# A change to a kernel

A Trainium2 kernel in raw Bass. Each change is traced through the code before it is run; then its result is given, and at the end why.

## The inputs

From the reference program:

~~~python
D_MODEL = 1024
BATCH = 1
SEQ = 256
DEPTH = 2
DEC_BATCH = 8
DEC_SEQ = 8
PAST_LEN = 256
PAGE_SIZE = 128
N_EVEN = (DEPTH + 1) // 2
N_ODD = DEPTH // 2
H_A = 4
DK_A = 128
DV_A = 128
CONV_A = 4
CHUNK_A = 64
QKV_A = H_A * (2 * DK_A + DV_A)
D_B = 512
CONV_B = 3
IN_EVEN = QKV_A + H_A * DV_A + 2 * H_A + 3 * D_B
CAT_EVEN = H_A * DV_A + D_B
H_C = 16
HD_C = 64
BRANCHES = ((128, 1), (512, 4), (2048, 16))
WINDOW_MAX = 2048
BAND_BLK = 128
N_GROUPS = 4
E_PER_GROUP = 8
TOP_K_IN_GROUP = 2
D_EXPERT = 256
EPS = 1e-6
kernel_name = 'hybrid_deltanet_shortconv_dilatedattn_hmoe_step'
~~~

The reference program's inputs, by name, type and shape:

~~~text
x_prompt: float32 [1, 256, 1024]
x_sample: float32 [8, 8, 1024]
state_a_ssm: float32 [1, 8, 4, 128, 128]
state_a_conv: float32 [1, 8, 3, 1536]
state_b_conv: float32 [1, 8, 2, 512]
cache_c_k: float32 [1, 8, 256, 16, 64]
cache_c_v: float32 [1, 8, 256, 16, 64]
c_prompt: float32 [1, 1024]
c_sample: float32 [8, 1024]
w_ada: float32 [2, 1024, 6144]
b_ada: float32 [2, 6144]
norm1: float32 [2, 1024]
norm2: float32 [2, 1024]
norm_f: float32 [1024]
w_in_even: float32 [1, 1024, 3592]
conv_a_w: float32 [1, 4, 1536]
a_log: float32 [1, 4]
dt_bias: float32 [1, 4]
o_gain_a: float32 [1, 128]
conv_b_w: float32 [1, 3, 512]
w_out_even: float32 [1, 1024, 1024]
w_qkv_odd: float32 [1, 1024, 3072]
w_out_odd: float32 [1, 1024, 1024]
w_router_group: float32 [2, 1024, 4]
b_router_group: float32 [2, 4]
w_router_expert: float32 [2, 1024, 32]
b_router_expert: float32 [2, 32]
w_exp_gate: float32 [2, 4, 8, 1024, 256]
w_exp_up: float32 [2, 4, 8, 1024, 256]
w_exp_down: float32 [2, 4, 8, 256, 1024]
~~~

## The kernel

This version passes the check below. Parts that the changes do not touch are left out, as marked.

~~~python
from contextlib import ExitStack
import numpy as np
import concourse.bass as bass
from concourse import mybir
F32 = mybir.dt.float32
F32R = mybir.dt.float32r
I32 = mybir.dt.int32
ALU = mybir.AluOpType
ACT = mybir.ActivationFunctionType
AX = mybir.AxisListType
P = 128
D = 1024
C = D // P
NP_, NS, NB = 256, 64, 8
LS = NS // NB
T = NP_ + NS
TT = [(0, 128), (128, 128), (256, 64)]
NCOND = 1 + NB
CG = 32
NCG = P // CG
H = 4
# ... lines 22 to 26 left out
NG, NE, DE = 4, 8, 256
# ... lines 28 to 32 left out
NBANK = 8
# ... lines 34 to 75 left out
def trunk_program(nc, I, O):
# ... lines 77 to 86 left out
    with ExitStack() as ctx:
# ... lines 88 to 94 left out
        with nc.sbuf_tensor("hT", [P, C, T], F32) as hT, nc.sbuf_tensor("scratch", [P, C, T], F32) as scratch:
# ... lines 96 to 101 left out
        mod = sb("mod", [P, 2, 6, C, NCOND])
        gainA = sb("gainA", [P, C, NCOND])
        cols = sb("cols", [P, C, 26])
        condT = sb("condT", [P, C, CG])
# ... lines 106 to 108 left out
        flag = sb("flag", [1, 1], I32)
        gates = sb("gates", [P, 3, 2 * NG * NE])
# ... lines 111 to 114 left out
        with nc.sbuf_tensor("arena", [P, ARENA], F32) as arena:
            pass
        BEFORE_PARTS = 11648
        with ExitStack() as split_parts:
            def part(name, shape, dt=F32R):
# ... lines 120 to 150 left out
        AT_AT = 12 * EW + 12 * T + 4 * T + 4 * EW + 4 * T + 4 * T + 8 * T + 12 * P
# ... lines 152 to 168 left out
        KQ_AT = 12 * EW + 12 * T + 4 * T + 4 * EW + 4 * T
        kq = arena[:, KQ_AT:KQ_AT + H * NB * CG].rearrange("p (h b w) -> p h b w", h=H, b=NB)
        GAM_AT = AT_AT - 12 * P
        kqs = arena[:, GAM_AT:GAM_AT + NB * P]
        kST, oS = [arena[:, GAM_AT + 1024 + 256 * i:GAM_AT + 1280 + 256 * i].rearrange("p (h x) -> p h x", h=H) for i in range(2)]
        ue = [arena[0:NS, x:x + D].rearrange("p (b v) -> p b v", b=NB) for x in (AT_AT, GAM_AT)]
# ... lines 175 to 182 left out
        colsO = sb("colsO", [P, 1])
        wab = sb("wab", [P, C, 8])
        dtb = sb("dtb", [P, 2, 4])
# ... lines 186 to 195 left out
        def squares(x, h):
# ... lines 197 to 202 left out
        stg = tiny[:, 0:12 * 27]
# ... lines 204 to 212 left out
        qz = A1["qz"].rearrange("p (b c w) -> p b c w", b=NB, c=C)
# ... lines 214 to 232 left out
        rt = tiny[:, :]
        ytok = arena[:, 0:3 * D].rearrange("p (t d) -> p t d", t=3)
        rank = arena[:, 27600:27600 + 96].rearrange("p (t e) -> p t e", t=3)
        chosen = arena[:, 27700:27700 + 96].rearrange("p (t e) -> p t e", t=3)
# ... lines 237 to 241 left out
        banks = ctx.enter_context(nc.psum_tensor("bank", [P, NBANK * 512], F32))
        bank = [banks[:, 512 * i:512 * i + 512] for i in range(NBANK)]
        tile_of, cursor = {}, 0
# ... lines 245 to 257 left out
        def tiles(name, n):
            tile_of[name] = len(bank_at)
            for _ in range(n):
                place()
        schedule = {"head": [], "mixer0": [], "mixer1": []}
        readers = {}
        LEVELS = [(s, [0, 1, 2] if s <= 4 else [0, 1]) for s in (2, 4, 8, 16, 32, 64)]
        def fills(part, step, *read_by, wide=False):
            nonlocal cursor
            schedule[part].append(("pe", step))
            if wide and cursor % NBANK == NBANK - 1:
                cursor += 1
            k = place()
            tile_of[step] = k
            readers[k] = list(read_by)
            if wide:
                wide_tiles.add(k)
                readers[place(counted=False)] = list(read_by)
        def makes(part, who, *steps):
            schedule[part] += [(who, step) for step in steps]
# ... lines 278 to 282 left out
        def ada_turn(part, l, u):
            fills(part, ("turn", l, u), ("dve", ("mod", l, u)))
            makes(part, "dve", ("mod", l, u))
        def ada_pairs(l, a, b):
            return [(l, u) for u in range(a, b, 2)]
        SPLIT_UNITS = [7, 12]
        def plan_head():
# ... lines 290 to 315 stand in the diff
        def plan_mixer0():
            M = "mixer0"
# ... lines 318 to 357 left out
            for m in range(22):
# ... lines 359 to 394 left out
                if m == 21:
                    makes(M, "dve", ("qd",))
# ... lines 397 to 407 stand in the diff
                fill()
# ... lines 409 to 411 left out
                for t in ts:
# ... lines 413 to 465 left out
        def plan_mixer1():
            M = "mixer1"
            for b in range(NB + 1):
                now, last = b < NB, b >= 1
# ... lines 470 to 480 left out
                if last:
                    fills(M, ("turn", 1, HEAD_UNITS + 2 * b - 2), ("dve", ("mod", 1, HEAD_UNITS + 2 * b - 2)))
                    fills(M, ("O", b - 1), ("act", ("aout", b - 1)))
                    fills(M, ("Os", b - 1), ("dve", ("son", b - 1)))
                if now:
                    fills(M, ("Ss", b), ("dve", ("smax", b)))
                if last:
                    fills(M, ("OT", b - 1), ("dve", ("sout", b - 1)))
                if now:
                    makes(M, "act", ("kt", b, 0))
# ... lines 491 to 500 stand in the diff
                if now:
                    makes(M, "act", ("row", 1, HEAD_UNITS + 2 * b))
                if last:
                    makes(M, "act", ("aout", b - 1))
# ... lines 505 to 512 stand in the diff
        def align_out():
            nonlocal cursor
            while cursor % NBANK != 6:
                cursor += 1
        newest_at = []
        plan_head()
        tile_of["norm01"], tile_of["nbc01"] = tile_of["stats",], tile_of["nbc",]
        for l in range(2):
            if l == 0:
                plan_mixer0()
            else:
                tiles("nbc11", 1)
                tiles("busy11", 1)
                tiles("qkv", 24)
                tiles("ktok", 6)
                tiles("vtok", 6)
                plan_mixer1()
            if l == 0:
                tile_of["out0"] = tile_of["oh", 0]
                for m in range(EARLY_OUT, C):
# ... lines 533 to 550 stand in the diff
                tiles("norm12", 1)
                tiles("nbc12", 1)
                tiles("lg1", 1)
                tiles("rt1", 1)
                tiles("ht1", 6)
                tiles("rk1", 1)
            newest_at.append(list(newest))
        bank_full = [sem(f"bank_full{i}") for i in range(NBANK)]
        def B(k):
            return bank[bank_at[k]]
# ... lines 561 to 564 left out
        def full(eng, k):
            eng.wait_ge(bank_full[bank_at[k]], turn_at[k])
# ... lines 567 to 581 left out
        slot_of, load_no, before = {}, {}, {}
# ... lines 583 to 591 left out
        for n in range(nunit):
            for l in range(2):
                if unit_of[f"moe{l}"] <= n < unit_of[f"moe{l}"] + 96:
                    p = n - unit_of[f"moe{l}"]
                    turn = [cycle[(spot + j) % len(cycle)] for j in range(0, len(cycle), 2)]
# ... lines 597 to 609 left out
        def ada_unit(l, u):
            pair = (l, u - u % 2)
            if pair in REST_PAIRS:
                return unit_of["ada_rest"] + 2 * REST_PAIRS.index(pair) + u % 2
            if pair in MID_PAIRS:
                return unit_of["ada_mid"] + 2 * MID_PAIRS.index(pair) + u % 2
            if l == 0:
                return unit_of["ada0"] + u
            n = u - HEAD_UNITS
            return unit_of["attend"] + 4 * (n // 2) + 1 + n % 2
# ... lines 620 to 631 left out
        def need_unit(pe, n):
            pe.wait_ge(unit_loaded[slot_of[n]], 16 * load_no[n])
        def slot(n, width=256):
            return place_of(n).rearrange("p (c n) -> p c n", n=width)
# ... lines 636 to 638 left out
        ld_x, ld_small, ld_router1 = sem("ld_x"), sem("ld_small"), sem("ld_router1")
# ... lines 640 to 647 left out
        def normed(tag):
            return [(f"xn{tag}", 0), f"rs{tag}"] + [(f"xn{tag}", c) for c in range(1, 4)] + \
                ([("lo", 1, 0)] if tag == "11" else []) + [(f"xn{tag}", c) for c in range(4, C)]
        DVE_ORDER = []
        for step in steps_of("head", "dve"):
            DVE_ORDER += ["root01"] if step == ("root",) else normed("01") if step == ("stats",) else [step]
        for l in range(2):
            DVE_ORDER += ["gain11", "root11"] + normed("11") if l else ["gain01", ("lo", 0, 0), ("lo", 0, 1)]
            for c in range(C):
                DVE_ORDER += [("hl", l, c)] + ([("lo", 1, 1)] if l == 1 and c == 2 else [])
            DVE_ORDER += [("lo", l, 2)]
            if l == 0:
                DVE_ORDER += steps_of("mixer0", "dve")
            else:
                DVE_ORDER += [("lo", 1, n) for n in range(NH, 24)] + [("vt", i) for i in range(6)]
                DVE_ORDER += steps_of("mixer1", "dve")
# ... lines 664 to 673 stand in the diff
            for c in range(C):
                order += [("hh", l, c)] + ([(f"hp{l}1", c + 4)] if c + 4 < C else []) + \
                         ([("hi", l, 1)] if l == 1 and c == 2 else [])
            return order + [("hi", l, 2)]
        ACT_ORDER = []
        for step in steps_of("head", "act"):
            ACT_ORDER += [("sq01", c) for c in range(C)] if step == ("squares",) else ["std01"] if step == ("stats",) else [step]
        for l in range(2):
            ACT_ORDER += (["std11"] if l else []) + first_chunks(l)
            if l == 0:
                ACT_ORDER += steps_of("mixer0", "act")
            else:
                for m in range(24):
                    ACT_ORDER += [("qkv", m)] + ([("hi", 1, m + NH)] if m + NH < 24 else [])
# ... lines 688 to 697 stand in the diff
        made = {"dve": 0, "act": 0, "pool": 0}
        def after(eng, who, name):
            s, order = ORDER[who]
            eng.wait_ge(s, order[name] + 1)
        def result(who, name, ins):
            s, order = ORDER[who]
            assert order[name] == made[who], (who, name, order[name], made[who])
            made[who] += 1
            ins.then_inc(s, 1)
# ... lines 707 to 726 left out
        def claim(pe, k):
            for x in (k, k + 1) if k in wide_tiles else (k,):
                if former[x] is not None:
                    for who, name in readers[former[x]]:
                        after(pe, who, name)
# ... lines 732 to 734 left out
        more = [{k: sem(f"more{l}_{k}") for k in PASS + ("next",) + tuple(f"twin{i}" for i in range(NX))} for l in range(2)]
# ... lines 736 to 743 left out
                unit_tile[ada_unit(l, u)] = tile_of["row", l, u // 2 * 2]
# ... lines 745 to 777 left out
        gate_v = I["w_exp_gate"].rearrange("l g e (p c) f -> (l g e) p (c f)", p=P)
        up_v = I["w_exp_up"].rearrange("l g e (p c) f -> (l g e) p (c f)", p=P)
# ... lines 780 to 785 stand in the diff
            n = unit_of[f"moe{l}"] + 2 * twin_at(k, j)
# ... lines 787 to 798 left out
        def load_router(eng, l, s):
            for dst, src in ((wr[l][:, :, 0:4], I["w_router_group"][l].rearrange("(c p) n -> p c n", p=P)),
                             (wr[l][:, :, 4:36], I["w_router_expert"][l].rearrange("(c p) n -> p c n", p=P)),
                             (br[l][:, 0:4], I["b_router_group"][l:l + 1].to_broadcast([P, 4])),
                             (br[l][:, 4:36], I["b_router_expert"][l:l + 1].to_broadcast([P, 32]))):
                eng.dma_start(dst, src).then_inc(s, 16)
# ... lines 805 to 830 left out
        def _(sp):
            def load(n, src, width=256):
                wait_slot(sp, n)
                sp.dma_start(slot(n, width), src).then_inc(unit_loaded[slot_of[n]], 16)
# ... lines 835 to 862 left out
            for dst, src in ((rowsM0[0:2], I["norm1"]), (rowsM0[2:4], I["norm2"]),
                             (rowsM0[4:5], I["norm_f"].rearrange("(a d) -> a d", a=1)),
                             (rowsM0[5:17], I["b_ada"].rearrange("l (j d) -> (l j) d", d=D)),
                             (rowsM0[17:18], I["c_prompt"]), (rowsM0[18:26], I["c_sample"])):
                sp.dma_start(dst, src).then_inc(ld_rowsM, 16)
# ... lines 868 to 892 stand in the diff
                load_experts(l, 0 if l else 2, 3 * PAIRS)
# ... lines 894 to 900 left out
        def _(pool):
            pool_steps = [0]
            def link(ins):
                pool_steps[0] += 1
                ins.then_inc(pstep, 1)
                pool.wait_ge(pstep, pool_steps[0])
            def norm_samples(tag):
                l, j = int(tag[0]), 0 if tag[1] == "1" else 3
                hs, xs = [x[:, :, NP_:T].rearrange("p c (b t) -> p c b t", b=NB) for x in (hT, xT)]
                of_token = rstd[:, NP_:T].rearrange("p (b t) -> p b t", b=NB).unsqueeze(1).to_broadcast([P, C, NB, LS])
                of_row = gainA[:, :, 1:NCOND].unsqueeze(3).to_broadcast([P, C, NB, LS])
                if tag == "01":
                    after(pool, "dve", f"rs{tag}")
# ... lines 914 to 920 stand in the diff
                    after(pool, "dve", f"rs{tag}")
                    link(pool.tensor_tensor(hs, hs, of_token, ALU.mult))
                result("pool", f"hs{tag}", pool.tensor_tensor(
                    hs, hs, mod[:, l, j, :, 1:NCOND].unsqueeze(3).to_broadcast([P, C, NB, LS]), ALU.add))
            pool.memset(ext[:, :, 0:HIST], 0.0)
            pool.memset(bx[:, :, 0:HIST], 0.0)
            after(pool, "dve", ("cols", 2))
# ... lines 928 to 932 left out
            for m in range(4):
# ... lines 934 to 939 stand in the diff
                    .then_inc(zeroed, 16)
# ... lines 941 to 989 left out
            full(pool, tile_of["kq",])
# ... lines 991 to 1018 left out
            pool.dma_start(A1["msk"], I["amasks"][:, 0:NACONST]).then_inc(ld_amask, 16)
# ... lines 1020 to 1050 left out
        def _(pe):
# ... lines 1052 to 1095 left out
            def project_out(l, rhs):
# ... lines 1097 to 1099 left out
                    else:
                        project_chunk(f"out{l}", m, out_tile(l, m), rhs)
# ... lines 1102 to 1117 stand in the diff
                if half:
                    need_unit(pe, u)
                    claim(pe, k)
                for c in range(4 * half, 4 * half + 4):
                    ins = pe.matmul(B(k)[:, 0:T], slot(u)[:, c, P * (m % 2):P * (m % 2) + P], rhs(c),
                                    start=(half == 1 and c == 4), stop=(half == 0 and c == 3))
                if not half:
                    filled(ins, k)
            def keep_warm(k, n):
                for _ in range(n):
                    pe.matmul(B(k)[:, P:P + T], K("ident"), const[:, 0:T], start=True, stop=True)
# ... lines 1129 to 1143 left out
            def ada_step(what, l, u):
                k = tile_of[what, l, u]
                claim(pe, k)
                if what == "turn":
                    after(pe, "act", ("row", l, u))
                    for i in range(4):
                        ins = pe.matmul(B(k)[:, NCOND * i:NCOND * i + NCOND], modrow(l, u)[:, P * i:P * i + P],
# ... lines 1151 to 1162 stand in the diff
                    k = tile_of[(what, *i)]
                    if what == "cols":
# ... lines 1165 to 1185 left out
            def mixer0():
# ... lines 1187 to 1197 left out
                for what, *i in steps_of("mixer0", "pe"):
# ... lines 1199 to 1205 left out
                    elif what == "ab":
                        pe.wait_ge(ld_small, 16 * NSMALL)
# ... lines 1208 to 1277 left out
                        transposes(k, [((n * h, n * h + n), XT[0:n, t, h, 0:n]) for h in range(H)])
                    elif what == "P":
# ... lines 1280 to 1285 stand in the diff
                        four(k, n, lambda h: PB[0:n, t, h, 0:n], lambda h: XT[0:n, t, h, 0:n])
                    elif what == "XP":
                        four(k, n, lambda h: XT[0:n, t, h, 0:n], lambda h: PB[0:n, t, h, 0:n])
                    elif what == "u":
                        after(pe, "dve", ("r", t) if t else ("xt", 64, 0))
                        claim(pe, k)
# ... lines 1292 to 1351 left out
            def mixer1():
# ... lines 1353 to 1360 left out
                for what, *i in steps_of("mixer1", "pe"):
# ... lines 1362 to 1404 left out
                    elif what == "Ss":
# ... lines 1406 to 1409 left out
                        for c in range(C):
                            strip = slice(CG * (c % NCG), CG * (c % NCG) + CG)
# ... lines 1412 to 1439 left out
            def router(l):
# ... lines 1441 to 1443 left out
                claim(pe, k)
                for c in range(C):
                    after(pe, "act", (f"hp{l}2", c))
                    pe.matmul(B(k)[0:36, 0:NP_], wr[l][:, c, :], hT[:, c, 0:NP_], start=(c == 0), stop=(c == C - 1))
                after(pe, "pool", f"hs{l}2")
# ... lines 1449 to 1458 stand in the diff
                for t in range(3):
                    ins = pe.transpose(B(k)[:, 36 * t:36 * t + 36], logits[:, P * t:P * t + P], I_(36))
                filled(ins, k)
                for i in range(6):
                    a, n = TT[i // 2]
                    k = tile_of[f"ht{l}"] + i
                    claim(pe, k)
# ... lines 1466 to 1471 left out
                                ins = pe.matmul(B(k)[r, P * j:P * j + P], src, I_(P), start=True, stop=True)
# ... lines 1473 to 1479 stand in the diff
                after(pe, "dve", f"chosen{l}")
                claim(pe, k)
                for t, (a, n) in enumerate(TT):
                    for t2 in range(t + 1):
                        n2 = TT[t2][1]
                        m = K("one", n2).to_broadcast([n2, n]) if t2 < t else K("upto", n)[:, 0:n]
                        for r in copies(n):
                            pe.matmul(B(k)[r, 32 * t:32 * t + 32], m, chosen[0:n2, t2, :], start=(t2 == 0), stop=(t2 == t))
                for t, (a, n) in enumerate(TT):
# ... lines 1489 to 1497 stand in the diff
                def gather(q, j):
                    if q or j >= 2:
                        pe.wait_ge(moe["odd" if j % 2 else "even"], 2 * QUADS * l + 2 * q + j // 2)
# ... lines 1501 to 1543 left out
                def turn(k):
# ... lines 1545 to 1644 left out
            def expert_pass(S, l, i):
# ... lines 1646 to 1691 left out
                def turn(k):
# ... lines 1693 to 1758 left out
            head()
            for l in range(2):
                norm(f"{l}1")
                if l == 0:
                    mixer0()
                else:
# ... lines 1765 to 1771 stand in the diff
                experts(l)
# ... lines 1773 to 1776 left out
        def sequences(flat):
            return flat[:, EP:EW].rearrange("p (b e) -> p b e", b=NB)[:, :, 0:LS]
        @block.scalar
        def _(act):
            steps = [0]
            def link(ins):
                steps[0] += 1
                ins.then_inc(astep, 1)
                act.wait_ge(astep, steps[0])
            act.dma_start(const[:, :], I["masks"]).then_inc(ld_const, 16)
            for t, (a, n) in enumerate(TT):
                src = I["x_prompt"][0, a:a + n] if t < 2 else I["x_sample"].rearrange("b t d -> (b t) d")
                act.dma_start(xload[0:n, t, :], src).then_inc(ld_x, 16)
            for dst, src in ((rowsA0[0:24], I["state_a_conv"][0].rearrange("b j n -> (b j) n")),
                             (rowsA0[24:28], I["conv_a_w"][0]),
# ... lines 1792 to 1804 stand in the diff
                if tag == "12":
                    after(act, "pool", "mixer1")
                act.activation(spare[:, :], K("one"), ACT.Sqrt)
                for c in range(C):
                    after(act, "dve", {"01": ("x", c), "02": ("xo0", c), "12": ("xo1", c)}[tag])
                    result("act", (f"sq{tag}", c), act.activation(scratch[:, c, :], xT[:, c, :], ACT.Square))
# ... lines 1811 to 1817 left out
            def norm_apply(tag):
                if tag == "02":
                    after(act, "pool", "mixer0")
                l, j = int(tag[0]), 0 if tag[1] == "1" else 3
                def shifted(c):
                    after(act, "dve", (f"xn{tag}", c))
                    result("act", (f"hp{tag}", c), act.activation(
                        hT[:, c, 0:NP_], scratch[:, c, 0:NP_], ACT.Identity,
# ... lines 1826 to 1837 stand in the diff
                    split_half(l, 1)
# ... lines 1839 to 1845 stand in the diff
                        shifted(c + 4)
# ... lines 1847 to 1856 left out
            def ada_row(l, u):
                k = tile_of["row", l, u]
                full(act, k)
                if (l, u) in TURN_BEFORE:
                    full(act, tile_of[("turn", *TURN_BEFORE[l, u])])
                result("act", ("row", l, u), copy(modrow(l, u), B(k)[:, :]))
            def mixer0():
# ... lines 1864 to 1867 left out
                for what, *i in steps_of("mixer0", "act"):
# ... lines 1869 to 1898 left out
                    elif what == "cv":
                        v, = i
                        after(act, "dve", ("conv", v))
                        acc = convacc[:, v % 2, :]
# ... lines 1903 to 1931 left out
                        k = tile_of["kq",]
# ... lines 1933 to 1948 left out
                        k = tile_of["P", i[0], t]
# ... lines 1950 to 1969 left out
            def mixer1():
# ... lines 1971 to 2049 left out
            def last_squares(S, l, i, added):
                act.activation(spare[:, :], K("one"), ACT.Sqrt)
                for m in range(C):
                    act.wait_ge(S["added"], added + m + 1)
                    act.activation(scratch[:, m, :], xT[:, m, :], ACT.Square).then_inc(S["squared"], 1)
                    if l == 1:
                        act.activation(yT[:, m, :], xT[:, m, :], ACT.Copy, scale=cols[:, m, 4:5]).then_inc(S["scaled"], 1)
# ... lines 2057 to 2083 left out
            def experts(l):
# ... lines 2085 to 2087 left out
                result("act", f"lg{l}", copy(logits[:, T:], B(k)[0:36, NP_:T]))
                for i in range(6):
                    k = tile_of[f"ht{l}"] + i
                    full(act, k)
                    result("act", (f"ht{l}", i), copy(token_part(htokh[:, :, :], i), by_eighth(B(k)[:, :])))
                after(act, "dve", f"rm{l}")
                result("act", f"re{l}", act.activation(rt[:, 60:72], rt[:, 48:60], ACT.Exp))
# ... lines 2095 to 2102 stand in the diff
                with act.If(v >= 1):
                    with act.Fori(0, PASSES - 1) as i:
                        expert_pass(more[l], l, i)
            for what, *i in steps_of("head", "act"):
                if what == "cond":
                    after(act, "dve", ("cols", 0))
                    result("act", ("cond",), act.activation(condT[:, :, 0:NCOND], cols[:, :, 17:26], ACT.Silu))
# ... lines 2110 to 2139 left out
        def _(dve):
            steps = [0]
            def link(ins):
                steps[0] += 1
                ins.then_inc(vstep, 1)
                dve.wait_ge(vstep, steps[0])
# ... lines 2146 to 2165 left out
            def norm_stats(tag):
                k = tile_of[f"nbc{tag}"]
                full(dve, k)
                for c in range(C):
                    result("dve", (f"xn{tag}", c), mul(scratch[:, c, 0:NP_], xT[:, c, 0:NP_], B(k)[:, 0:NP_]))
                    if tag == "11" and c == 3:
                        split_half(1, 0)
                    if c == 0:
                        result("dve", f"rs{tag}", dve.tensor_copy(rstd[:, NP_:T], B(k)[:, NP_:T]))
# ... lines 2175 to 2202 left out
            def mod_step(l, u):
                k = tile_of["turn", l, u]
                full(dve, k)
                j, c0 = u // 4, 2 * (u % 4)
                bias = cols[:, c0:c0 + 4, 5 + 6 * l + j:6 + 6 * l + j].to_broadcast([P, 4, NCOND])
                result("dve", ("mod", l, u), add(mod[:, l, j, c0:c0 + 4, :],
                                                 B(k)[:, 0:4 * NCOND].rearrange("p (c n) -> p c n", c=4), bias))
            def mixer0():
# ... lines 2211 to 2217 left out
                for what, *i in steps_of("mixer0", "dve"):
# ... lines 2219 to 2226 left out
                    elif what == "gab":
# ... lines 2228 to 2230 left out
                        dve.wait_ge(ld_small, 16 * NSMALL)
# ... lines 2232 to 2332 left out
                    elif what == "xt1":
                        after(dve, "dve", ("at", t))
                        link(mul(XT[0:n, t, :, 0:n], AT[0:n, t, :, 0:n], level(1, n)))
                        result("dve", step, dve.tensor_tensor(
                            XT[0:n, t, :, 0:n], K("ident", n)[:, 0:n].unsqueeze(1).to_broadcast([n, H, n]),
# ... lines 2338 to 2340 left out
                        full(dve, k)
                        result("dve", step, mul(qkg[0:n, t, :, 0:n], system(k, n), gam[0:n, t, :, 0:n]))
# ... lines 2343 to 2348 stand in the diff
                        full(dve, k)
                        if not last_level(i[0], t):
# ... lines 2351 to 2353 left out
                    elif what == "xi":
# ... lines 2355 to 2406 left out
                    elif what == "on":
# ... lines 2408 to 2412 left out
                        hs = slice(2 * i[0], 2 * i[0] + 2)
# ... lines 2414 to 2421 left out
            def mixer1():
# ... lines 2423 to 2437 left out
                        k = tile_of["S", n]
# ... lines 2439 to 2476 left out
            def router(l):
                k = tile_of[f"rt{l}"]
                lg = small[:, :, 0:36]
# ... lines 2480 to 2508 left out
                link(stt(el, oh1, NEG, el, ALU.mult, ALU.add))
                link(first_of(oh2, el, m2, tmp8, topv, 8))
                result("dve", f"rt2{l}", dve.tensor_tensor(rt[:, 300:303], m2, m1, ALU.subtract))
                both = v3(320, 8)
                link(add(both, oh1, oh2))
                for t in range(3):
# ... lines 2515 to 2522 stand in the diff
                full(dve, k)
                stt(rank, B(k)[:, 0:96].rearrange("p (t n) -> p t n", t=3), 1000.0, chosen, ALU.add, ALU.mult)
                result("dve", f"rank{l}", dve.tensor_reduce(rt[0:1, 30:31], B(k)[0:1, 96:128], AX.X, ALU.max))
                after(dve, "dve", f"rank{l}")
                link(dve.tensor_scalar(rank, rank, -1001.0, None, ALU.add))
            def low_part(l, i):
                after(dve, "act", (f"ht{l}", i))
                k = tile_of[f"ht{l}"] + i
                rows, low = (slice(0, P), htokl) if i < 4 else (slice(NS, P), htokh)
                result("dve", (f"hk{l}", i), dve.tensor_tensor(
                    token_part(low[rows], i), by_eighth(B(k)[rows, :]),
                    token_part(htokh[rows], i).bitcast(F32), ALU.subtract))
            def router_gates(l):
                oh1, oh2 = [rt[:, x:x + 24].rearrange("p (t n) -> p t n", t=3) for x in (248, 272)]
# ... lines 2537 to 2544 stand in the diff
                link(stt(number, oh2, float(T), number, ALU.mult, ALU.add))
                for t in range(3):
                    mul(gates[:, t, NG * NE:].rearrange("p (g e) -> p g e", g=NG),
                        number[:, t, :].unsqueeze(1).to_broadcast([P, NG, NE]), b3(onehot[:, t, :], NE))
                psum_, r_, w1, w2 = rt[:, 18:21], rt[:, 303:306], rt[:, 24:27], rt[:, 27:30]
                link(dve.tensor_reduce(psum_, rt[:, 60:72].rearrange("p (t n) -> p t n", t=3), AX.X, ALU.add))
# ... lines 2551 to 2577 left out
            def first_pass(l):
# ... lines 2579 to 2600 left out
                def add_fold(t):
# ... lines 2602 to 2609 left out
                    part = tiny[:, :].rearrange("p (c b t) -> p c b t", c=C, b=NB)
# ... lines 2611 to 2650 left out
            def expert_pass(S, l, i):
# ... lines 2652 to 2678 left out
                for q in range(QUADS):
                    for h in range(2):
# ... lines 2681 to 2683 left out
                        stt(hid.rearrange("p (f x) -> p x f", f=2), sg.rearrange("p (x f) -> p x f", f=2), gslot[:, k:k + 1],
                            bank[0][:, 256:512].rearrange("p (x f) -> p x f", f=2), ALU.mult, ALU.mult).then_inc(S["hid"], 1)
# ... lines 2686 to 2731 left out
            for l in range(2):
# ... lines 2733 to 2751 left out
                after(dve, "dve", (f"xo{l}", C - 1))
# ... lines 2753 to 2761 stand in the diff
            norm_root("f")
# ... lines 2763 to 2786 left out
    ins = {name: nc.dram_tensor(f"in_{name}_dram", a.shape, _mybir.dt.from_np(a.dtype), kind="ExternalInput").ap()
           for name, a in given.items()}
# ... lines 2789 to 2793 left out
~~~

## The check

Each version is built for the chip and then run in the instruction-level simulator with its race detector on. The run must end, and the outputs must be finite and agree with the reference within bounds. A version can fail by a data race, a semaphore race, a deadlock, NaN or inf, wrong values, a read of memory that it has not written, or a refusal by the build. The simulator fills memory that was never written with NaN and refuses most reads of bytes that still belong to an earlier tile.

## Change 1, to the kernel above

~~~diff
--- before.py
+++ after.py
@@ -290,26 +290,24 @@
             fills("head", ("cols", 0), ("dve", ("cols", 0)))
             makes("head", "dve", ("cols", 0))
             makes("head", "act", ("cond",))
+            for c in range(C):
+                fills("head", ("x", c), ("dve", ("x", c)))
+                makes("head", "dve", ("x", c))
+                if c >= 2:
+                    makes("head", "dve", ("acc", "01", c - 1))
+            makes("head", "dve", ("acc", "01", C - 1))
+            makes("head", "act", ("squares",))
+            for i in (1, 2):
+                fills("head", ("cols", i), ("dve", ("cols", i)))
+                makes("head", "dve", ("cols", i))
+            fills("head", ("stats",), ("act", "std01"))
+            makes("head", "act", ("stats",))
+            makes("head", "dve", ("root",))
             for u in range(0, HEAD_UNITS, 2):
                 ada_rows("head", 0, u)
                 if u:
                     ada_turn("head", 0, u - 2)
-                if u == 2:
-                    for i in (1, 2):
-                        fills("head", ("cols", i), ("dve", ("cols", i)))
-                        makes("head", "dve", ("cols", i))
-                    for c in range(C):
-                        fills("head", ("x", c), ("dve", ("x", c)))
-                        makes("head", "dve", ("x", c))
-                        if c >= 2:
-                            makes("head", "dve", ("acc", "01", c - 1))
-                    makes("head", "dve", ("acc", "01", C - 1))
-                    makes("head", "act", ("squares",))
-                if u == 4:
-                    fills("head", ("stats",), ("act", "std01"))
-                    makes("head", "act", ("stats",))
-                    makes("head", "dve", ("root",))
-                if u == 6:
+                else:
                     fills("head", ("nbc",), ("dve", ("xn01", C - 1)))
                     makes("head", "dve", ("stats",))
             ada_turn("head", 0, HEAD_UNITS - 2)
@@ -397,11 +395,13 @@
                     for t in range(3):
                         fills(M, ("xt0", t), ("act", ("x0", t)))
                         makes(M, "act", ("x0", t))
-            for s, ts in LEVELS:
-                makes(M, "dve", *[("lt", s, t) for t in ts])
+            makes(M, "dve", *[("lt", 2, t) for t in range(3)])
+            for x, (s, ts) in enumerate(LEVELS):
                 for t in ts:
                     fills(M, ("P", s, t), ("act", ("pb", s, t)))
                     makes(M, "act", ("pb", s, t))
+                if x + 1 < len(LEVELS):
+                    makes(M, "dve", *[("lt", LEVELS[x + 1][0], t) for t in LEVELS[x + 1][1]])
                 if s == 32:
                     fills(M, ("kq",), ("act", ("kqs",)), wide=True)
                     makes(M, "act", ("kqs",))
@@ -491,10 +491,14 @@
                     makes(M, "dve", ("amax", b))
                 if last:
                     makes(M, "act", ("apT", b - 1))
-                    makes(M, "dve", ("spr", b - 1), ("mod", 1, HEAD_UNITS + 2 * b - 2), ("son", b - 1))
+                    makes(M, "dve", ("spr", b - 1))
                 if now:
                     makes(M, "act", ("aexp", b), ("kt", b, 1))
-                    makes(M, "dve", ("apr", b), ("smax", b))
+                    makes(M, "dve", ("apr", b))
+                if last:
+                    makes(M, "dve", ("mod", 1, HEAD_UNITS + 2 * b - 2), ("son", b - 1))
+                if now:
+                    makes(M, "dve", ("smax", b))
                 if last:
                     makes(M, "act", ("spT", b - 1))
                     makes(M, "dve", ("sout", b - 1))
@@ -505,8 +509,8 @@
                 if now:
                     makes(M, "act", ("sexp", b))
         HEAD_UNITS = 8
-        MID_PAIRS = ada_pairs(0, 20, 24) + ada_pairs(1, 4, 8)
-        REST_PAIRS = ada_pairs(0, HEAD_UNITS, 20) + ada_pairs(1, 0, 4)
+        MID_PAIRS = ada_pairs(1, 4, 8)
+        REST_PAIRS = ada_pairs(0, HEAD_UNITS, 24) + ada_pairs(1, 0, 4)
         EARLY_OUT = 3
         def last_level(s, t):
             return s == 64 or (s == 4 and t == 2)
@@ -533,18 +537,14 @@
                     tile_of["oh", m] = place()
                 tiles(("row", *MID_PAIRS[0]), 1)
                 tiles("norm02", 1)
+                tiles("nbc02", 1)
                 tiles(("turn", *MID_PAIRS[0]), 1)
-                tiles("nbc02", 1)
-                tiles(("row", *MID_PAIRS[1]), 1)
                 tiles("lg0", 1)
-                tiles(("turn", *MID_PAIRS[1]), 1)
                 tiles("rt0", 1)
                 tiles("ht0", 6)
-                tiles(("row", *MID_PAIRS[2]), 1)
+                tiles(("row", *MID_PAIRS[1]), 1)
                 tiles("rk0", 1)
-                tiles(("turn", *MID_PAIRS[2]), 1)
-                tiles(("row", *MID_PAIRS[3]), 1)
-                tiles(("turn", *MID_PAIRS[3]), 1)
+                tiles(("turn", *MID_PAIRS[1]), 1)
             else:
                 for m in range(C):
                     tile_of["oh1", m] = place()
@@ -664,10 +664,10 @@
             for m in range(C):
                 DVE_ORDER += [(f"xo{l}", m)] + ([("acc", f"{l}2", m - 1)] if m >= 2 else [])
             mids = [[("mod", *pair)] if l == 0 else [] for pair in MID_PAIRS]
-            DVE_ORDER += [("acc", f"{l}2", C - 1), f"gain{l}2", f"root{l}2"] + mids[0] + normed(f"{l}2")
-            DVE_ORDER += [f"rt{l}", f"rm{l}", f"oh{l}", f"rt2{l}", f"chosen{l}"] + mids[1]
+            DVE_ORDER += [("acc", f"{l}2", C - 1), f"gain{l}2", f"root{l}2"] + normed(f"{l}2") + mids[0]
+            DVE_ORDER += [f"rt{l}", f"rm{l}", f"oh{l}", f"rt2{l}", f"chosen{l}"]
             DVE_ORDER += [(f"hk{l}", i) for i in range(4)] + [f"rank{l}"]
-            DVE_ORDER += [(f"hk{l}", 4), (f"hk{l}", 5)] + mids[2] + mids[3] + [f"gates{l}", f"flag{l}"]
+            DVE_ORDER += [(f"hk{l}", 4), (f"hk{l}", 5)] + mids[1] + [f"gates{l}", f"flag{l}"]
         DVE_ORDER += ["rootf"] + [("yt", i) for i in (1, 3, 5)]
         def first_chunks(l):
             order = [("hi", l, 0)] + ([("hi", l, 1)] if l == 0 else []) + [(f"hp{l}1", c) for c in range(4)]
@@ -688,10 +688,10 @@
                 ACT_ORDER += [("ktok", i) for i in range(6)]
                 ACT_ORDER += steps_of("mixer1", "act")
             mids = [[("row", *pair)] if l == 0 else [] for pair in MID_PAIRS]
-            ACT_ORDER += [(f"sq{l}2", c) for c in range(C)] + mids[0] + [f"std{l}2"] + [(f"hp{l}2", c) for c in range(C)] + mids[1]
-            ACT_ORDER += [f"lg{l}"] + [(f"ht{l}", i) for i in range(6)] + [f"re{l}", f"re2{l}"] + mids[2] + mids[3]
+            ACT_ORDER += [(f"sq{l}2", c) for c in range(C)] + mids[0] + [f"std{l}2"] + [(f"hp{l}2", c) for c in range(C)]
+            ACT_ORDER += [f"lg{l}"] + [(f"ht{l}", i) for i in range(6)] + [f"re{l}", f"re2{l}"] + mids[1]
         ACT_ORDER += ["stdf"] + [("yt", i) for i in (0, 2, 4)]
-        POOL_ORDER = ["hist", "hs01", "stg", "kq"] + [("dec", h) for h in range(H)] + [("ue", h) for h in range(H)] + ["mixer0", "hs02", "hs11", "qz0", "qcells", "qz", "mixer1", "hs12"]
+        POOL_ORDER = ["hist", "hs01_0", "hs01_1", "hs01_2", "hs01_3", "stg", "kq"] + [("dec", h) for h in range(H)] + [("ue", h) for h in range(H)] + ["mixer0", "hs02", "hs11", "qz0", "qcells", "qz", "mixer1", "hs12"]
         ORDER = {"dve": (dve_results, {n: i for i, n in enumerate(DVE_ORDER)}),
                  "act": (act_results, {n: i for i, n in enumerate(ACT_ORDER)}),
                  "pool": (pool_results, {n: i for i, n in enumerate(POOL_ORDER)})}
@@ -780,6 +780,10 @@
         down_v = I["w_exp_down"].rearrange("l g e (p f) d -> (l g e) p (f d)", p=P)
         def wide(w, a):
             return w.rearrange("(c p) n -> p c n", p=P)[:, :, a:a + 256]
+        def ada_half(n):
+            l, u = divmod(n, 24)
+            half, a = u % 2, 256 * (u - u % 2)
+            return I["w_ada"][l].rearrange("(c p) n -> p c n", p=P)[:, NCG * half:NCG * half + NCG, a:a + 512]
         def expert_parts(k):
             return [(gate_v, 2 * k), (up_v, 2 * k), (gate_v, 2 * k + 1), (up_v, 2 * k + 1), (down_v, 2 * k), (down_v, 2 * k + 1)]
         def expert_twin(l, k, j):
@@ -868,25 +872,25 @@
             for l in range(2):
                 if l == 0:
                     for u in range(HEAD_UNITS):
-                        load(ada_unit(0, u), wide(I["w_ada"][0], 256 * u))
+                        load(ada_unit(0, u), ada_half(u), 512)
                     for u in range(14):
                         load(unit_of["in"] + u, wide(I["w_in_even"][0], 256 * u if u < 8 else 256 * u + 8))
                     for m, a in REST_PAIRS:
                         for u in (a, a + 1):
-                            load(ada_unit(m, u), wide(I["w_ada"][m], 256 * u))
+                            load(ada_unit(m, u), ada_half(24 * m + u), 512)
                     for u in range(4):
                         load(unit_of["out0"] + u, wide(I["w_out_even"][0], 256 * u))
                     load_experts(0, 0, 2)
                     for m, a in MID_PAIRS:
                         for u in (a, a + 1):
-                            load(ada_unit(m, u), wide(I["w_ada"][m], 256 * u))
+                            load(ada_unit(m, u), ada_half(24 * m + u), 512)
                 else:
                     for u in range(12):
                         load(unit_of["qkv"] + u, wide(I["w_qkv_odd"][0], 256 * u))
                     for b in range(NB):
                         load(cache_unit("K", b), I["cache_c_k"][0, b].rearrange("(p a) h d -> p a (h d)", a=2), D)
                         for u in (HEAD_UNITS + 2 * b, HEAD_UNITS + 2 * b + 1):
-                            load(ada_unit(1, u), wide(I["w_ada"][1], 256 * u))
+                            load(ada_unit(1, u), ada_half(24 + u), 512)
                         load(cache_unit("V", b), I["cache_c_v"][0, b].rearrange("(p a) h d -> p a (h d)", a=2), D)
                     for u in range(4):
                         load(unit_of["out1"] + u, wide(I["w_out_odd"][0], 256 * u))
@@ -914,7 +918,12 @@
                     part = tiny[:, :].rearrange("p (c b t) -> p c b t", c=C, b=NB)
                     link(pool.tensor_tensor(part, xs, of_token, ALU.mult))
                     after(pool, "dve", f"gain{tag}")
-                    link(pool.tensor_tensor(hs, part, of_row, ALU.mult))
+                    for i in range(4):
+                        of = slice(2 * i, 2 * i + 2)
+                        link(pool.tensor_tensor(hs[:, of], part[:, of], of_row[:, of], ALU.mult))
+                        result("pool", f"hs{tag}_{i}", pool.tensor_tensor(
+                            hs[:, of], hs[:, of], mod[:, l, j, of, 1:NCOND].unsqueeze(3).to_broadcast([P, 2, NB, LS]), ALU.add))
+                    return
                 else:
                     after(pool, "dve", f"gain{tag}")
                     link(pool.tensor_tensor(hs, xs, of_row, ALU.mult))
@@ -934,6 +943,13 @@
                 ins = pool.tensor_copy(bxs[:, m, :, 1:HIST], colsB[:, m, 0:16].rearrange("p (b j) -> p b j", b=NB))
             result("pool", "hist", ins)
             norm_samples("01")
+            pool.dma_start(wab[:, :, :], I["w_in_even"][0].rearrange("(c p) n -> p c n", p=P)[:, :, 2048:2056])\
+                .then_inc(ld_small, 16)
+            pool.dma_start(dtb[:, 0, :], I["dt_bias"][0:1].to_broadcast([P, 4])).then_inc(ld_small, 16)
+            pool.dma_start(dtb[:, 1, :], I["a_log"][0:1].to_broadcast([P, 4])).then_inc(ld_small, 16)
+            with nc.allow_non_contiguous_dma(reason="a column of 128 gains"):
+                pool.dma_start(colsO[:, :], I["o_gain_a"].rearrange("a p -> p a")).then_inc(ld_small, 16)
+            load_router(pool, 0, ld_small)
             for l in range(2):
                 pool.dma_start(combine[l].ap().rearrange("(a p) d -> p a d", p=P),
                                I["amasks"][:, NACONST:NACONST + D].unsqueeze(1).to_broadcast([P, 2 * T // P, D]))\
@@ -1102,16 +1118,14 @@
                 k = tile_of[f"norm{l}2"]
                 if l == 0:
                     ada_step("row", *MID_PAIRS[0])
+                    claim(pe, tile_of[f"ht{l}"])
                 else:
                     claim(pe, tile_of[f"ht{l}"])
                     keep_warm(tile_of[f"ht{l}"], 3)
                 claim(pe, k)
                 after(pe, "dve", ("acc", f"{l}2", C - 1))
                 filled(token_squares(B(k), C - 1, True, True), k)
-                if l == 0:
-                    ada_step("turn", *MID_PAIRS[0])
-                else:
-                    keep_warm(tile_of[f"ht{l}"], 1)
+                keep_warm(tile_of[f"ht{l}"], 1)
             def out_half(m, half, rhs):
                 k = out_tile(0, m)
                 u = unit_of["out0"] + m // 2
@@ -1151,12 +1165,11 @@
                                         K("fold"), start=True, stop=True)
                     filled(ins, k)
                     return
-                for v in range(2):
-                    need_unit(pe, ada_unit(l, u + v))
-                    for c in range(C):
-                        strip = slice(CG * (c % NCG), CG * (c % NCG) + CG)
-                        ins = pe.matmul(B(k)[strip, 256 * v:256 * v + 256], condT[:, c, :],
-                                        slot(ada_unit(l, u + v))[:, c, :], start=(c < NCG), stop=(c >= C - NCG))
+                for half in range(2):
+                    need_unit(pe, ada_unit(l, u + half))
+                    for c in range(NCG):
+                        ins = pe.matmul(B(k)[CG * c:CG * c + CG, :], condT[:, NCG * half + c, :],
+                                        slot(ada_unit(l, u + half), 512)[:, c, :], start=(half == 0), stop=(half == 1))
                 filled(ins, k)
             def head():
                 for what, *i in steps_of("head", "pe"):
@@ -1280,6 +1293,8 @@
                         after(pe, "dve", ("lt", *i))
                         if i[0] == 2:
                             after(pe, "act", ("x0", t))
+                        else:
+                            after(pe, "dve", ("xi", i[0] // 2, t))
                         four(k, n, lambda h: LT[0:n, t, h, 0:n], lambda h: X[0:n, t, h, 0:n])
                     elif what == "XPt":
                         after(pe, "act", ("pb", *i))
@@ -1449,10 +1464,7 @@
                 for c in range(C):
                     ins = pe.matmul(B(k)[0:36, NP_:T], wr[l][:, c, :], hT[:, c, NP_:T], start=(c == 0), stop=(c == C - 1))
                 filled(ins, k)
-                if l == 0:
-                    ada_step("turn", *MID_PAIRS[1])
-                else:
-                    keep_warm(tile_of[f"ht{l}"], 1)
+                keep_warm(tile_of[f"ht{l}"], 1)
                 k = tile_of[f"rt{l}"]
                 claim(pe, k)
                 after(pe, "act", f"lg{l}")
@@ -1473,7 +1485,7 @@
                     filled(ins, k)
                 k = tile_of[f"rk{l}"]
                 if l == 0:
-                    ada_step("row", *MID_PAIRS[2])
+                    ada_step("row", *MID_PAIRS[1])
                 else:
                     after(pe, "dve", f"rt{l}")
                     keep_warm(tile_of[f"rt{l}"], 2)
@@ -1489,9 +1501,8 @@
                     ins = pe.matmul(B(k)[:, 96:128], K("one", n).to_broadcast([n, P]), chosen[0:n, t, :], start=(t == 0), stop=(t == 2))
                 filled(ins, k)
                 if l == 0:
-                    ada_step("turn", *MID_PAIRS[2])
-                    ada_step("row", *MID_PAIRS[3])
-                    ada_step("turn", *MID_PAIRS[3])
+                    ada_step("turn", *MID_PAIRS[1])
+                    keep_warm(tile_of[("row", *MID_PAIRS[1])], 1)
                 else:
                     keep_warm(tile_of[f"rt{l}"], 3)
             def first_pass(l):
@@ -1765,7 +1776,7 @@
                     mixer1()
                 norm_spread(f"{l}2")
                 if l == 0:
-                    ada_step("row", *MID_PAIRS[1])
+                    ada_step("turn", *MID_PAIRS[0])
                 else:
                     keep_warm(tile_of[f"ht{l}"], 2)
                 router(l)
@@ -1792,13 +1803,6 @@
                              (rowsB0[0:16], I["state_b_conv"][0].rearrange("b j n -> (b j) n")),
                              (rowsB0[16:19], I["conv_b_w"][0])):
                 act.dma_start(dst, src).then_inc(ld_rows, 16)
-            with nc.allow_non_contiguous_dma(reason="a column of 128 gains"):
-                act.dma_start(colsO[:, :], I["o_gain_a"].rearrange("a p -> p a")).then_inc(ld_small, 16)
-            act.dma_start(wab[:, :, :], I["w_in_even"][0].rearrange("(c p) n -> p c n", p=P)[:, :, 2048:2056])\
-               .then_inc(ld_small, 16)
-            act.dma_start(dtb[:, 0, :], I["dt_bias"][0:1].to_broadcast([P, 4])).then_inc(ld_small, 16)
-            act.dma_start(dtb[:, 1, :], I["a_log"][0:1].to_broadcast([P, 4])).then_inc(ld_small, 16)
-            load_router(act, 0, ld_small)
             def copy(dst, src):
                 return act.activation(dst, src, ACT.Copy)
             def norm_squares(tag):
@@ -1826,12 +1830,12 @@
                         scale=gainA[:, c, 0:1], bias=mod[:, l, j, c, 0:1]))
                 def rounded(c):
                     after(act, "act", (f"hp{tag}", c))
+                    if tag == "01" and c % 2 == 0:
+                        after(act, "pool", f"hs01_{c // 2}")
                     result("act", ("hh", l, c), copy(hTh[:, c, :], hT[:, c, :]))
                 if j == 3:
                     for c in range(C):
                         shifted(c)
-                    if l == 0:
-                        ada_row(*MID_PAIRS[1])
                     return
                 split_half(l, 0)
                 if l == 0:
@@ -1839,7 +1843,8 @@
                     after(act, "dve", "gain01")
                 for c in range(4):
                     shifted(c)
-                after(act, "pool", f"hs{tag}")
+                if l:
+                    after(act, "pool", f"hs{tag}")
                 for c in range(C):
                     rounded(c)
                     if c + 4 < C:
@@ -2095,8 +2100,7 @@
                 after(act, "dve", f"rt2{l}")
                 result("act", f"re2{l}", act.activation(rt[:, 303:306], rt[:, 300:303], ACT.Exp))
                 if l == 0:
-                    ada_row(*MID_PAIRS[2])
-                    ada_row(*MID_PAIRS[3])
+                    ada_row(*MID_PAIRS[1])
                 first_pass(l)
                 after(act, "dve", f"flag{l}")
                 v = act.value_load(flag[:, :], min_val=0, max_val=1)
@@ -2343,6 +2347,8 @@
                     elif what == "qd":
                         result("dve", step, mul(qd, cT[:, 0:4, :], eG))
                     elif what == "lt":
+                        if i[0] > 2:
+                            full(dve, tile_of["P", i[0] // 2, t])
                         result("dve", step, mul(LT[0:n, t, :, 0:n], AT[0:n, t, :, 0:n], level(i[0], n)))
                     elif what == "xt":
                         k = tile_of["XPt", i[0], t]
@@ -2515,8 +2521,6 @@
                     ins = mul(chosen[:, t, :].rearrange("p (g e) -> p g e", g=NG),
                               both[:, t, :].unsqueeze(1).to_broadcast([P, NG, NE]), b3(onehot[:, t, :], NE))
                 result("dve", f"chosen{l}", ins)
-                if l == 0:
-                    mod_step(*MID_PAIRS[1])
                 for i in range(4):
                     low_part(l, i)
                 k = tile_of[f"rk{l}"]
@@ -2537,8 +2541,7 @@
                 for i in (4, 5):
                     low_part(l, i)
                 if l == 0:
-                    mod_step(*MID_PAIRS[2])
-                    mod_step(*MID_PAIRS[3])
+                    mod_step(*MID_PAIRS[1])
                 after(dve, "act", f"re2{l}")
                 both, number = [rt[:, x:x + 24].rearrange("p (t n) -> p t n", t=3) for x in (320, 224)]
                 link(mul(number, both, b3(K("row"), 8)))
@@ -2753,9 +2756,9 @@
                 after(dve, "pool", f"mixer{l}")
                 result("dve", f"gain{l}2", norm_gain(f"{l}2"))
                 norm_root(f"{l}2")
+                norm_stats(f"{l}2")
                 if l == 0:
                     mod_step(*MID_PAIRS[0])
-                norm_stats(f"{l}2")
                 norm_apply(f"{l}2")
                 router(l)
                 experts(l)
~~~

### Trace

1. The hunks in order.
 - Head plan: `x`, `cols 1/2`, `stats` move before the row pairs, and `nbc` goes to u = 0. This shifts the bank rotation.
 - mixer0 plan: `lt` of the next level is emitted after the `P` tiles of this level (LT buffer).
 - mixer1 plan: DVE order becomes `spr, apr, mod, son, smax`.
 - MID_PAIRS shrinks to 2 pairs and REST_PAIRS grows to 10.
 - The layer 0 tile list, DVE_ORDER and ACT_ORDER follow; POOL_ORDER has `hs01_0..3`.
 - `ada_half` and the SP loads: [P, 4, 512] slots instead of [P, 8, 256].
 - Pool: `hs01` in four parts, and eight small DMAs move from ACT to Pool (`ld_small`).
 - PE: row matmuls by halves, the `xi` wait, new `keep_warm` calls. ACT and DVE: matching removals and moves, and a `full` wait for `lt`.

2. Head banks. Counting from cols0 at relative bank 0: x0..x7 take 1..7,0; cols1 1, cols2 2, stats 3, row0 4, nbc 5, row2 6, turn0 7, row4 0, turn2 1, row6 2, turn4 3, turn6 4 (one tile per `fills`, assuming `ada_rows` places one). Can a claim wait on something later? nbc claims x4's bank, read by DVE `("x",4)`, which is earlier. turn0 claims x6's bank, also earlier. turn4 claims the stats bank, whose reader is `std01`, before row0 on ACT. All readers precede, so this closes.

3. Head order across engines. ACT: cond, squares, std01, row0. DVE: x, acc, cols1, cols2, root01, normed, then mod 0. PE: stats, row0, nbc. row0 needs cond, and cond needs `("cols", 0)`, made first. nbc needs root01, which needs std01, which needs stats; none needs a row. `mod_step` reads `cols[:, c0:c0 + 4, 5 + 6 * l + j...]`, and index 5..16 is the b_ada part of rowsM0, the same tensor that gives 17:26 to `cond` after `("cols", 0)`. Pool's history copies wait for `("cols", 2)`, still produced. No cycle.

4. Squares now come before cols 1 and 2. ACT writes `scratch[:, c, :]` while rowsA0 and rowsB0 still await their transposes. Do those rows share bytes with scratch? Their placement is in left-out lines, and no printed line makes them overlap. This stays an unseen risk.

5. Row matmuls. `ada_half(u)` for u = 5: half 1, a = 1024, rows of chunks 4..7, columns 1024..1535. The slot viewed with width 512 is 4 x 512 = 2048 elements, the same as 8 x 256. Shapes [P,4,512] agree. For l = 1, u = 22: n = 46 and divmod gives (1, 22), a = 5632, ending at 6144, the width of w_ada.

6. PSUM accumulation. Strip c receives chunk c with start at half 0 and chunk c + 4 with stop at half 1. The Trainium skill's PSUM page says `first_mm` clears a bank for the quadrants written. Each strip is exactly one quadrant of 32 partitions, one start per strip, 512 fp32 = 2 KiB = one bank. Half 1 adds to set bits. The fold over strips sums the four strips as before. In the old code strip c also held chunks c and c + 4. The values are unchanged. `filled` attaches to the last matmul; matmuls complete in program order by the TensorE page.

7. `hs01` parts. Each i multiplies `part[:, of]` by `of_row[:, of]`, linked, then adds mod with shape [P, 2, NB, LS]. Chunks 0-1, 2-3, 4-5, 6-7 are covered. `return` skips the old result, so POOL_ORDER's four names are counted 0..3 in order. Does mod exist by then? `gain01` follows every head DVE step in DVE_ORDER, and Pool waits for it. ACT's `rounded(c)` waits for `hs01_{c // 2}` at even c before reading `hT[:, c, :]`, and odd c follows on the same ACT queue. Closed. Each core of Pool keeps its own partitions, and each dependent step is linked anyway.

8. Small DMAs. wab, two dtb, colsO and four from the router: 8 increments of 16, the same number as removed. Pool issues them after `gain01`. The printed waits on it, in `gab` and `ab` in mixer0, are for `16 * NSMALL`, the total. DVE reaches `gain01` with no printed wait on ld_small before it, so no cycle. Plain copies with no cast are legal from Pool; the runs are many (about 1024 per router or wab load). The strided column keeps its permission block.

9. `lt` moved early. DVE overwrites LT for level 4 after `full(dve, tile_of["P", 2, t])`, so PE's reads of LT at level 2 are complete. For level 8, t in 0,1, the tile ("P", 4, t) exists. For 64, ("P", 32, t) exists. The bank count is monotone from PE alone, so wait_ge is met by that fill or later ones only. LT is closed.

10. X and XT. Formerly `lt(s)` came after `xi(s/2)` on DVE, so P(s) inherited that. Now P(s,t) adds `after(pe, "dve", ("xi", i[0] // 2, t))`. xi is skipped only at last levels: s = 64, or (4, 2). P(4,2) waits xi(2,2), P(8,0) waits xi(4,0); both exist. XPt(s) reads XT, which `xt(s/2)` wrote. Its cover is that xt precedes xi on DVE; the order is in left-out lines. PB is rewritten after P(s), hence after xi(s/2), which presupposes XP(s/2) complete and earlier PE reads with it.

11. Could `lt(4)` before `xt(2)` deadlock? It waits only for P(2,t), which needs `lt(2,t)` and `x0`. P(2,1) claims a bank read by earlier steps. No reader is a later DVE step.

12. mixer1: `apr(b)` ahead of `mod, son(b-1)`. It needs `aexp(b)`, placed on ACT after `apT(b-1)` and before `spT(b-1)`. aexp needs amax(b), already earlier on DVE. son needs Os, which may need spT; spT follows aexp on ACT with nothing waiting on son visible. No cycle shows. smax stays after son.

13. Layer 0 tail tiles, row0 = p: norm p+1, nbc p+2, turn p+3, lg p+4, rt p+5, ht p+6..p+11, row1 p+12, rk p+13, turn1 p+14. PE issues row0, norm, nbc, turn0, lg, rt, ht, row1, rk, turn1: matching. `claim(ht0)` early waits for the reader of p-2, an output tile, long filled; `keep_warm` then writes a bank nobody reads until ht0. The later `keep_warm` on row1's bank follows turn1, which waits for ACT's row copy, so ACT has read the bank. rk (p+13) and the last ht tiles are in other banks.

14. Orders: DVE has normed, mod0, rt..., hk 4/5, mod1, gates; code runs norm_stats, mod_step, router, low_part, mod_step. ACT has row0 before std02 and row1 after re2, in agreement with the code. Each pair of (0,20),(0,22) now lies in REST_PAIRS, 10 pairs; whether mixer0's planner places all ten is in left-out lines.

15. Weighing. No printed line gives a fault. The riskiest new access is DVE's early overwrite of LT, closed by `full(dve, tile_of["P", i[0] // 2, t])`, with the `xi` wait guarding X. Remaining doubt is in the unseen staging of rowsA0/rowsB0, the xt/xi order and the placement of ten rest pairs. The forecast is that the version passes.

Verdict before the run: it passes the check (chance of passing: 75 in 100).

### Result

The version passed the check. It also gave the right result on a Trainium2 chip.

## Why change 1 passed

A near version failed with a data race:

~~~text
PsumBankConflict: PSUM bank conflict (core 0): DVE READ(bank) and the earlier PE WRITE(bank) both use PSUM bank 7, partitions 0-31, and nothing orders them: the earlier instruction is PE instruction #1248 and engine DVE is only synchronized with PE instructions through #1243.
Prior Instruction I-3231 :  PE Matmult out=[dt.float32@bank_set+3712:[[4096, 128], [1, 320]]] in=[dt.float32@const_set:[[1567, 128], [1, 320]], dt.float32@const_set:[[1567, 128], [1, 128]]] start_tensor_calc=True stop_tensor_calc=True tile_size=(128, 128) tile_position=(0, 0) 
[cut]
~~~

From that version to this one:

~~~diff
--- before.py
+++ after.py
@@ -517,5 +517,5 @@
         def align_out():
             nonlocal cursor
-            while cursor % NBANK != 0:
+            while cursor % NBANK != 6:
                 cursor += 1
         newest_at = []
@@ -1503,5 +1503,7 @@
                 if l == 0:
                     ada_step("turn", *MID_PAIRS[1])
-                keep_warm(tile_of[f"rt{l}"], 3 - 2 * (l == 0))
+                    keep_warm(tile_of[("row", *MID_PAIRS[1])], 1)
+                else:
+                    keep_warm(tile_of[f"rt{l}"], 3)
             def first_pass(l):
                 def gather(q, j):
~~~

The easiest place to break is the dummy matmul after the last layer 0 turn. Counting from the first mid row as p, the tile list gives rt0 p+5, ht0 p+6 to p+11, the second row p+12, rk0 p+13 and its turn p+14. With eight banks, rk0 has rt0's bank and the row has lg0's.

The near version warmed rt0's bank there. `keep_warm` writes `B(k)[:, P:P + T]`, and the message's `bank_set+3712` is 7 x 512 + 128 with 320 columns: bank 7. The DVE read is likely the rank step's `B(k)[:, 0:96]` or `96:128`. The ids fit: rk0's last matmul #1243, four turn matmuls, then the warm matmul #1248. The columns are disjoint, but the message and the Trainium skill's PSUM page judge by bank and quadrant.

This version writes `keep_warm(tile_of[("row", *MID_PAIRS[1])], 1)`. The turn before it executes `after(pe, "act", ("row", l, u))`, so ACT has read that bank, and rk0 is one bank away. Layer 1 may keep rt1, since rk1 is seven tiles later. The `align_out` edit turns all these banks together and cannot separate rt0 from rk0.

The trace in hindsight. The forecast was right. Step 13 decided it: it counted the tail tiles, placed row1 at p+12 and rk at p+13, and closed the warm write with ACT's row copy. Step 15 ranked the early LT overwrite as riskiest, while the near run broke at the warm matmul; step 13 had closed that, without noting that rt0 and rk0 share a bank. Steps 4, 10, 11, 12 and 14 rested partly on left-out lines. For this version the result settles the doubts about row staging against scratch, the xt/xi order and the placement of ten rest pairs.

To carry over. When tiles are removed from a rotating PSUM bank list, recount modulo the bank count which live tile shares the bank of each unclaimed dummy matmul, and name the wait that puts that tile's reader before it; disjoint columns do not help.
